# A change to a kernel

A Trainium2 kernel in raw Bass. Each change is traced through the code before it is run; then its result is given, and at the end why.

## The inputs

From the reference program:

~~~python
D_MODEL = 1024
BATCH = 1
SEQ = 512
DEPTH = 1
DEC_BATCH = 8
DEC_SEQ = 1
PAST_LEN = 4096
PAGE_SIZE = 128
D_MIX = D_MODEL
D_POOL = D_MIX // 4
D_CONV = D_MIX // 4
D_LRU = D_MIX // 2
D_IN = D_POOL + 2 * D_CONV + 2 * D_LRU
SPLITS = (D_POOL, D_POOL + D_CONV, D_POOL + 2 * D_CONV, D_POOL + 2 * D_CONV + D_LRU)
POOL_WINDOWS = (2, 4, 8, 16)
N_POOL_GROUPS = len(POOL_WINDOWS)
POOL_GROUP = D_POOL // N_POOL_GROUPS
POOL_BUF = max(POOL_WINDOWS) - 1
CONV_WIDTH = 31
CONV_BUF = CONV_WIDTH - 1
LRU_CONV_WIDTH = 4
LRU_BUF = LRU_CONV_WIDTH - 1
LRU_HEADS = 8
LRU_HEAD_DIM = D_LRU // LRU_HEADS
LRU_C = 8.0
N_EXPERTS = 32
TOP_K = 4
D_FF = D_MODEL
SWIGLU_ALPHA = 1.702
SWIGLU_LIMIT = 7.0
MOE_BLOCK = 128
RMS_EPS = 1e-6
LN_EPS = 1e-5
kernel_name = "hybrid_pool_conformer_rglru_moe_decoder_step"
~~~

The reference program's inputs, by name, type and shape:

~~~text
x_prompt: float32 [1, 512, 1024]
x_sample: float32 [8, 1, 1024]
state_pool: float32 [1, 8, 15, 256]
state_conv: float32 [1, 8, 30, 256]
state_lru_conv: float32 [1, 8, 3, 512]
state_lru_h: float32 [1, 8, 512]
c_prompt: float32 [1, 1024]
c_sample: float32 [8, 1024]
ada_w: float32 [1, 1024, 6144]
ada_b: float32 [1, 6144]
norm1_g: float32 [1, 1024]
w_in: float32 [1, 1024, 1792]
pool_w: float32 [1, 4, 64, 64]
pool_scale: float32 [1, 256]
conv_dw: float32 [1, 31, 256]
conv_b: float32 [1, 256]
conv_ln_g: float32 [1, 256]
conv_ln_b: float32 [1, 256]
lru_conv_w: float32 [1, 4, 512]
lru_conv_b: float32 [1, 512]
lru_wa: float32 [1, 8, 64, 64]
lru_ba: float32 [1, 512]
lru_wx: float32 [1, 8, 64, 64]
lru_bx: float32 [1, 512]
lru_lambda: float32 [1, 512]
w_out: float32 [1, 1024, 1024]
norm2_g: float32 [1, 1024]
router_w: float32 [1, 1024, 32]
router_b: float32 [1, 32]
moe_w_gate: float32 [1, 32, 1024, 1024]
moe_b_gate: float32 [1, 32, 1024]
moe_w_up: float32 [1, 32, 1024, 1024]
moe_b_up: float32 [1, 32, 1024]
moe_w_down: float32 [1, 32, 1024, 1024]
moe_b_down: float32 [1, 32, 1024]
final_g: float32 [1024]
~~~

## The kernel

This version passes the check below. Parts that the changes do not touch are left out, as marked.

~~~python
from contextlib import ExitStack
import concourse.bass as bass
from concourse import mybir
F32 = mybir.dt.float32
F32R = mybir.dt.float32r
I32 = mybir.dt.int32
U32 = mybir.dt.uint32
ALU = mybir.AluOpType
ACT = mybir.ActivationFunctionType
AX = mybir.AxisListType
P = 128
D = 1024
KC = D // P
SEQ, NB = 512, 8
TOK = SEQ + NB
TT = SEQ // P + 1
ROWS = [P] * (TT - 1) + [NB]
NC = NB + 1
D_POOL, D_CONV, D_LRU = 256, 256, 512
D_IN = D_POOL + 2 * D_CONV + 2 * D_LRU
PB, CB, LB = 15, 30, 3
CW, LW = 31, 4
# ... lines 23 to 29 stand in the diff
WIN = D_IN // 256
ADA_B = 16
WOUT = 4
C_WIN, C_ADAB, C_WOUT = ADA_A, ADA_A + WIN, ADA_A + WIN + ADA_B
C_MOE = C_WOUT + WOUT
# ... lines 35 to 53 stand in the diff
SLOT = ([0, 1, 2, 3, 4, 5, 6, 7] + [0, 1, 2, 3, 4, 0, 1] + [2, 3, 4, 5, 6, 7, 0, 1, 2, 3, 4, 5, 6, 7, 0, 1]
        + [2, 3, 4, 0])
# ... lines 56 to 58 left out
def trunk_program(nc, x_prompt, x_sample, state_pool, state_conv, state_lru_conv, state_lru_h, c_prompt, c_sample,
# ... lines 60 to 65 left out
    def place(start, *items):
        out, at = [], base + start
        for name, shape, dt in items:
            out.append(nc.alloc_sbuf_tensor_at(name, shape, dt, offset=at))
            n = 4
            for s in shape[1:]:
                n *= s
            at += -(-n // 32) * 32
        assert at <= top, (name, at, top)
        return out, at - base
    (w_lo, w_hi), _ = place(0, ("w_lo", [P, R_LO, CH], F32R), ("w_hi", [P, R_HI, CH], F32R))
# ... lines 77 to 87 left out
    (hT_hi, hT_lo), W0 = place(A0, ("hT_hi", [P, KC, TOK], F32R), ("hT_lo", [P, KC, TOK], F32R))
    (oT, oS, _), OEND = place(A0, ("oT", [P, TT - 1, 2, KC, P], F32R), ("oS", [P, KC, NB], F32), ("oS_pad", [P, KC, NB], F32))
    assert OEND <= W0
    (scr1,), _ = place(A0, ("scr1", [P, D], F32))
    (W,), Z0 = place(W0, ("W", [P, 10, TOK], F32))
    (x1,), _ = place(W0, ("x1", [P, TT, D], F32))
    PW = PB + SEQ
    (tail,), _ = place(W0, ("tail", [38, 3 * 512], F32))
# ... lines 96 to 113 left out
    (btab,), _ = place(B2, ("btab", [P, 2, 512], F32R))
# ... lines 115 to 123 left out
     task_hot, xsel, xsel2, idx_f, krow, kcol, over, under, onehot, rankc), R1 = place(
# ... lines 125 to 131 left out
        ("under", [E, E], F32), ("onehot", [E, E], F32), ("rankc", [E, 1], F32))
    assert R0 <= B2 and R1 <= W0, (R0, R1, A0, B2, W0)
# ... lines 134 to 146 stand in the diff
        ("g2s", [NB, D], F32), ("WT", [E, TT, P], F32), ("diag", [P, 2, K_PE, P], F32))
    (acc, out_t, sq_e), T1 = place(0, ("acc", [P, 2, D], F32), ("out_t", [P, 2, D], F32), ("sq_e", [P, D], F32))
# ... lines 149 to 152 left out
    h2_d = nc.dram_tensor("h2_scratch", (TOK, D), F32).ap()
    y_d = nc.dram_tensor("y_scratch", (TOK * K * 2, 512), F32).ap()
    ctx = ExitStack()
    with ctx:
        psum = ctx.enter_context(nc.psum_tensor("psum", [P, 8, 512], F32))
        bk = [psum[:, i, :] for i in range(8)]
# ... lines 159 to 162 left out
        def sem(name):
            return ctx.enter_context(nc.semaphore(name))
# ... lines 165 to 167 left out
        m_used = sem("m_used")
# ... lines 169 to 187 left out
        ada_sc, cvs_zero, stack_sp, stack_pl, conv_ps, conv_ev, wdiag_done = (
            sem("ada_sc"), sem("cvs_zero"), sem("stack_sp"), sem("stack_pl"), sem("conv_ps"), sem("conv_ev"), sem("wdiag_done"))
        x2_loaded, wo_ps, x2_done, x2_spill = sem("x2_loaded"), sem("wo_ps"), sem("x2_done"), sem("x2_spill")
        sd2_done, h2_ready, h2_spill, h2T_ps, h2T_done, logit_ps = (
            sem("sd2_done"), sem("h2_ready"), [sem("h2_spill0"), sem("h2_spill1")], sem("h2T_ps"), sem("h2T_done"), sem("logit_ps"))
        exp_in, exp_done, o_split, mu_ps, pp_done, slots_done, idx_ps, tables_done = (
            sem("exp_in"), sem("exp_done"), sem("o_split"), sem("mu_ps"), sem("pp_done"), sem("slots_done"),
            sem("idx_ps"), sem("tables_done"))
        tail_read = sem("tail_read")
        x_rows = [sem("x_rows0"), sem("x_rows1")]
# ... lines 198 to 204 stand in the diff
            sem("e_loaded"), sem("WT_ps"), sem("WT_done"), sem("yb_ps"), sem("fetched0"),
            sem("fetched1"), sem("acc_done"), sem("out_ready"), sem("out_sent"))
        sde_done, diag_done, rows_summed = sem("sde_done"), sem("diag_done"), sem("rows_summed")
        out_sent2 = sem("out_sent2")
# ... lines 209 to 222 left out
        def z_wait(eng, z):
            if z % 2:
                eng.wait_ge(chunk_used, C_WIN + z // 2 + 1)
            else:
                eng.wait_ge(z_ps, z // 2 + 1)
# ... lines 228 to 231 left out
        def slot_of(c):
            return SLOT[c], SLOT[:c].count(SLOT[c])
        def slot_before(c):
# ... lines 235 to 265 stand in the diff
                with eng.If(q < n):
                    cycle(q)
            return n
        def wo_wait(eng, t):
            if t == TT - 1:
                eng.wait_ge(chunk_used, C_WOUT + WOUT)
            else:
                eng.wait_ge(wo_ps, t + 1)
# ... lines 274 to 277 left out
        def _(sp):
# ... lines 279 to 281 left out
            def load(c, src):
                slot = SLOT[c]
# ... lines 284 to 328 left out
            def rows_of(mat, e, j):
                order = "(k p) n -> p k n" if mat is moe_w_down else "(p k) n -> p k n"
                if isinstance(e, int):
                    m = mat[0, e].rearrange(order, p=P)
                else:
                    m = mat[0, bass.ds(e, 1)].rearrange("o " + order.replace("p k n", "p (o k) n"), p=P)
# ... lines 335 to 379 stand in the diff
                    sp.wait_ge(m_used, q * 12 + (12 * E + c - 11))
                    m_load((12 + c) % NBUF, rows_of((moe_w_gate, moe_w_up, moe_w_down)[c // 4], e, c % 4))
            n = extras(sp, extra)
            sp.wait_ge(m_used, 372)
# ... lines 384 to 388 left out
            sp.dma_start(g2b[:, :], mod_d[NB:NC, 3 * D:4 * D].to_broadcast([P, D])).then_inc(e_loaded, 16)
            sp.dma_start(fgb[:, :], final_g.rearrange("(a n) -> a n", a=1).to_broadcast([P, D])).then_inc(e_loaded, 16)
# ... lines 391 to 398 stand in the diff
                    sp.wait_ge(rows_summed, t - 1)
                sp.dma_start(yrow[0:ROWS[t], t % 2, :, :],
                             y_d[t * P * K * 2:(t * P + ROWS[t]) * K * 2, :].rearrange("(p j h) d -> p j (h d)", j=K, h=2))\
                    .then_inc([fetched, fetched2][t % 2], 16)
            for t in range(TT):
                sp.wait_ge(out_ready, t + 1)
                dst = y_prompt[0].rearrange("(t p) d -> t p d", p=P)[t] if t < TT - 1 else \
# ... lines 406 to 410 left out
        def _(g):
            n_chain = [0]
            def link(ins):
                n_chain[0] += 1
                ins.then_inc(pool_chain, 1)
                g.wait_ge(pool_chain, n_chain[0])
# ... lines 417 to 480 left out
                g.wait_ge(x2_done, 2 * t + 2)
                g.dma_start(x2_d[t * P:t * P + ROWS[t], :], x2[0:ROWS[t], t, :]).then_inc(x2_spill, 16)
# ... lines 483 to 547 stand in the diff
        def _(act):
            ac = nc.scalar
            n_chain = [0]
            def link(ins):
                n_chain[0] += 1
                ins.then_inc(act_chain, 1)
                act.wait_ge(act_chain, n_chain[0])
            def hi(c):
                slot, use = slot_of(c)
                act.wait_ge(raw_full[slot], 16 * (use + 1))
                if split_no(c) >= R_HI:
                    before = c - R_HI if c < C_WOUT else c - R_HI - ADA_B
# ... lines 560 to 741 left out
            for t in range(TT):
# ... lines 743 to 746 left out
                link(ac.activation(cols[0:r, c2:c2 + 1], cols[0:r, c2:c2 + 1], ACT.Identity,
                                   bias=cols[0:r, c2 + 1:c2 + 2]))
                ac.activation(cols[0:r, SD2 + t:SD2 + t + 1], cols[0:r, c2:c2 + 1], ACT.Sqrt, scale=1.0 / D,
                              bias=cols[0:r, EPS:EPS + 1]).then_inc(sd2_done, 1)
# ... lines 751 to 755 left out
                ac.activation(h2T[:, :, 0:r], psum[:, 2:4, :].rearrange("p a (k r) -> p (a k) r", k=4)[:, :, 0:r],
                              ACT.Copy).then_inc(h2T_done, 1)
            act.wait_ge(exp_in, 1)
            ac.activation(wts[:, :, :], wts[:, :, :], ACT.Exp).then_inc(exp_done, 1)
            act.wait_ge(tail_out, 128)
# ... lines 761 to 807 stand in the diff
            ac.activation(WT[:, 0:4, :].rearrange("p a b -> p (a b)"), bk[0][0:E, :], ACT.Copy)
            ac.activation(WT[:, 4, :], bk[1][0:E, 0:P], ACT.Copy).then_inc(WT_done, 1)
# ... lines 810 to 828 left out
        def _(dve):
# ... lines 830 to 835 left out
            def link(ins):
                dve.wait_ge(dve_chain, mark(ins))
# ... lines 838 to 864 left out
            src = bk[4][:, 0:KC * NC].rearrange("p (k c) -> p k c", k=KC)
# ... lines 866 to 1090 left out
            cnt, xe, base_, lowa, higha, cap, tmp, over_ = (smallE[:, i, :] for i in range(8))
# ... lines 1092 to 1098 left out
            v.tensor_scalar(onehot[:, :], iota0[0:E, 0:E], rankc[:, 0:1], None, ALU.is_equal).then_inc(keys_done, 1)
            link(v.scalar_tensor_tensor(pp[:, :, :], bk[5][:, 0:TT * E].rearrange("p (t e) -> p t e", t=TT), 1.0,
# ... lines 1101 to 1116 stand in the diff
                link(v.scalar_tensor_tensor(xe, over_, float(P * b), xe, ALU.is_gt, ALU.add))
            link(v.tensor_tensor_scan(base_, ones[:, 0:E], xe, 0.0, ALU.mult, ALU.add))
            link(v.tensor_copy(task_i[:, N_AT:N_AT + 1], base_[0:1, E - 1:E]))
            bx = lambda x: x.unsqueeze(1).to_broadcast([P, XTRA, E])
# ... lines 1121 to 1127 stand in the diff
            link(v.tensor_tensor(rowm[:, :, :], pp[:, :, :], bc(cap), ALU.is_gt))
            link(v.tensor_tensor(rowm[:, :, :], rowm[:, :, :], bc(higha), ALU.mult))
# ... lines 1130 to 1139 left out
            flat = lambda x: x[:, :, :].rearrange("p t j -> p (t j)").unsqueeze(2)
# ... lines 1141 to 1154 left out
            total = choice[:, :, 0:1]
# ... lines 1156 to 1162 left out
            dve.wait_ge(idx_ps, 1)
            found = bk[3][:, 0:COLS]
# ... lines 1165 to 1219 stand in the diff
                r, b = ROWS[t], t % 2
# ... lines 1221 to 1243 left out
        def _(pe):
            mm = nc.tensor.matmul
# ... lines 1246 to 1249 left out
            def turn(out, src, rows):
                return nc.tensor.transpose(out, src, ident[0:rows, 0:rows])
# ... lines 1252 to 1442 left out
            def project_samples():
                pe.wait_ge(x2_done, 2 * (TT - 3) + 2)
                for kk in range(KC):
                    parts = [chunk(C_WOUT + 2 * n + kk // 4) for n in range(2)]
# ... lines 1447 to 1496 left out
            mm(bk[4][:, 0:E], ones[0:E, :], over[:, :], start=True, stop=True).then_inc(ranks_ps, 1)
            pe.wait_ge(keys_done, 2)
            mm(bk[6][:, 0:E], ecol[:, :], onehot[:, :], start=True, stop=True).then_inc(ids_ps, 1)
            pe.wait_ge(slots_done, 1)
            for i in range(TT * K):
# ... lines 1502 to 1606 stand in the diff
                last = turn(out, wfull[:, t, :], P)
# ... lines 1608 to 1630 left out
def kernel(**inputs):
# ... lines 1632 to 1636 left out
    for name in _INS:
        a = np.ascontiguousarray(inputs[name])
        arrays[f"in_{name}"] = a
        args.append(nc.dram_tensor(f"in_{name}", a.shape, F32, kind="ExternalInput").ap())
    for i, shape in enumerate(_OUTS):
        args.append(nc.dram_tensor(f"out_{i}", shape, F32, kind="ExternalOutput").ap())
# ... lines 1643 to 1645 left out
~~~

## The check

Each version is built for the chip and then run in the instruction-level simulator with its race detector on. The run must end, and the outputs must be finite and agree with the reference within bounds. A version can fail by a data race, a semaphore race, a deadlock, NaN or inf, wrong values, a read of memory that it has not written, or a refusal by the build. The simulator fills memory that was never written with NaN and refuses most reads of bytes that still belong to an earlier tile.

## Change 1, to the kernel above

~~~diff
--- before.py
+++ after.py
@@ -23,7 +23,8 @@
 E, K, DFF = 32, 4, 1024
 K_PE = 2
 XTRA = 24
-COLS = 24 + XTRA
+MAIN = 25
+COLS = MAIN + XTRA
 CH = 2048
 R_LO, R_HI = 8, 4
 ADA_A = 8
@@ -35,19 +36,36 @@
 NBUF = 18
 N_AT = 60
 GLU_MAX = 6.99995324
-BLOCKS = (2, 2, 2, 3, 1, 1, 1, 3, 1, 1, 1, 2, 1, 1)
-RANKS = (0, 1, 4, 2, 12, 13, 14, 3, 15, 16, 17, 5, 18, 19)
-PRE, REP = 11, 7
-RANK_STEP = (1, 2, 2)
-G_BANKS = ((0, 1), (4, 5), (4, 5), (4, 5, 0), (1,), (1,), (1,), (4, 5, 0), (1,), (1,), (1,), (4, 5), (1,), (1,))
-U_BANKS = ((2, 3), (0, 1), (0, 1), (1, 2, 3), (2,), (2,), (2,), (1, 2, 3), (2,), (2,), (2,), (0, 1), (2,), (2,))
-D_BANKS = ((2, 3), (2, 3), (4, 5), (3, 0, 4), (3,), (3,), (4,), (3, 0, 4), (3,), (3,), (3,), (4, 5), (3,), (3,))
-Y_BUFS = ((0, 1), (2, 3), (4, 0), (1, 2, 3), (4,), (0,), (1,), (2, 3, 4), (0,), (1,), (2,), (3, 0), (1,), (2,))
-TURNS = {-1: ((0, 0, 0),), 0: ((1, 1, 1),), 1: ((0, 0, 6),), 2: ((1, 1, 2), (0, 2, 3)), 3: ((1, 0, 14),),
-         4: ((0, 1, 4), (1, 2, 5)), 5: ((0, 0, 15),), 6: (), 7: ((1, 1, 7),), 8: ((0, 0, 16),), 9: (), 10: ((0, 0, 17),),
-         11: ((1, 1, 8),), 12: (), 13: ((0, 0, 18),)}
-NEXT_COL = {(0, 0): 6, (0, 6): 3, (0, 3): 4, (0, 4): 15, (0, 15): 16, (0, 16): 17, (0, 17): 18, (0, 18): 19,
-            (1, 1): 2, (1, 2): 14, (1, 14): 5, (1, 5): 7, (1, 7): 8, (1, 8): 9}
+ORDER = (0, 1, 13, 14, 4, 15, 16, 5, 17, 18, 6, 8, 9, 10, 11, 12, 7, 19, 20, 21, 22, 2, 23, 24, 25, 26, 27, 28, 3, 29, 30, 31)
+def unit_of(rank):
+    return rank + 17 + min(rank - 13, 0) - 2 * (rank < 4) - 2 * (rank < 3)
+def width_of(rank):
+    return 2 + (rank < 13) + (rank < 8) + (rank < 4) - 2 * (rank < 2)
+WIDTH = [width_of(r) for r in ORDER]
+BLOCKS = {2: (64,), 3: (64, 32), 4: (64, 64), 5: (64, 64, 32)}
+G_BANKS = {2: (0,), 3: (0, 1), 4: (0, 1), 5: (0, 1, 3)}
+U_BANKS = {2: (1,), 3: (5, 1), 4: (4, 5), 5: (4, 5, 3)}
+D_BANKS = {2: (2,), 3: (2, 3), 4: (2, 3), 5: (2, 3, 4)}
+T_BANKS = (6, 7, 4)
+Y_BUFS = 5
+def plan_turns():
+    made, turns = set(), [[] for _ in range(E + 1)]
+    for s, r in enumerate(ORDER):
+        col = unit_of(r) // 2
+        if col not in made:
+            made.add(col)
+            rows = {2: P, 3: 96, 4: P, 5: P}[WIDTH[s]]
+            turns[s].append((col, rows, 0 if WIDTH[s] == 2 else 1))
+        if WIDTH[s] == 5:
+            turns[s - 1].append((col + 1, 32, 2))
+    flat = [(s - 1, t) for s in range(E + 1) for t in turns[s]]
+    return [[(n,) + t for n, (c, t) in enumerate(flat) if c == s - 1] for s in range(E + 1)], [t for _, t in flat]
+TURNS, GATHERS = plan_turns()
+def blocks_before(s):
+    return sum(len(BLOCKS[w]) for w in WIDTH[:s])
+def turns_before(s):
+    return sum(len(t) for t in TURNS[:s + 1])
+ALL_BLOCKS, ALL_TURNS = blocks_before(E), turns_before(E)
 PRM_LOADS, BC_LOADS = 34, 3
 X2_SLOTS = (5, 6, 7, 1)
 WIN_ORDER = [1, 2, 3, 5, 0, 4, 6]
@@ -134,13 +152,12 @@
     (glu, act_t, aT, xa, xb, yst_a), M0 = place(
         A0, ("glu", [P, 3, 512], F32), ("act_t", [P, 3, 512], F32), ("aT", [P, 3, 4, P], F32), ("xa", [P, KC, P], F32),
         ("xb", [P, KC, P], F32), ("yst_a", [P, 3, 512], F32))
-    (xc, yst_b), M1 = place(W0, ("xc", [P, KC, 64], F32), ("yst_b", [P, 2, 512], F32))
-    (xrow, raw2, sel, gidx, sidx, sunit, gcur0, gcur1, scur0, scur1, scur2, scur3, scur4), M2 = place(
+    (xc, yst_b), M1 = place(W0, ("xc", [P, KC, 32], F32), ("yst_b", [P, 2, 512], F32))
+    (xrow, raw2, sel, gidx, sidx, sunit, qunit, gcur0, scur0, scur1), M2 = place(
         N0, ("xrow", [P, 2, D], F32), ("raw2", [P, NBUF - 12, CH], F32), ("sel", [P, P], F32R),
-        ("gidx", [P, COLS], I32), ("sidx", [P, COLS], I32), ("sunit", [P, COLS, 2], I32), ("gcur0", [P, 1], I32),
-        ("gcur1", [P, 1], I32), ("scur0", [P, 1], I32), ("scur1", [P, 1], I32), ("scur2", [P, 1], I32),
-        ("scur3", [P, 1], I32), ("scur4", [P, 1], I32))
-    gcur, scur, xt = (gcur0, gcur1), (scur0, scur1, scur2, scur3, scur4), (xa, xb, xc)
+        ("gidx", [P, COLS], I32), ("sidx", [P, COLS], I32), ("sunit", [P, COLS, 2], I32), ("qunit", [P, 15, 2], I32), ("gcur0", [P, 1], I32),
+        ("scur0", [P, 1], I32), ("scur1", [P, 1], I32))
+    scur, xt = (scur0, scur1), (xa, xb, xc)
     assert M0 <= W0 and M1 <= N0 and M2 <= B2, (M0, W0, M1, N0, M2, B2)
     (x2e, g2b, fgb, bdn, g2s, WT, diag), T0 = place(
         6 * CH * 4, ("x2e", [P, TT, D], F32), ("g2b", [P, D], F32), ("fgb", [P, D], F32), ("bdn", [E, D], F32),
@@ -198,7 +215,7 @@
         xt_ps, xg_a, xg_d, sel_done = sem("xt_ps"), sem("xg_a"), sem("xg_d"), sem("sel_done")
         glu_done, u_done, act_done, at_ps, aT_a = (
             sem("glu_done"), sem("u_done"), sem("act_done"), sem("at_ps"), sem("aT_a"))
-        y_a, cur_done, cur_set = sem("y_a"), sem("cur_done"), sem("cur_set")
+        y_a, cur_done, cur_set, units_done = sem("y_a"), sem("cur_done"), sem("cur_set"), sem("units_done")
         y_out = [sem(f"y_out{i}") for i in range(5)]
         keys_done, ranks_ps, ids_ps = sem("keys_done"), sem("ranks_ps"), sem("ids_ps")
         e_loaded, WT_ps, WT_done, yb_ps, fetched, fetched2, acc_done, out_ready, out_sent = (
@@ -235,31 +252,24 @@
             return max(b for b in range(c) if SLOT[b] == SLOT[c])
         def buf(n):
             return raw[:, n, :] if n < 12 else raw2[:, n - 12, :]
-        def val(c, k, i):
-            return c if i is None else i * k + c
         def first_chunk(s):
             return 12 * s - 4 if s else 0
-        def gate_end(s, i):
-            return val(first_chunk(s) + 4, 36, i)
-        def up_end(s, i):
-            return val(first_chunk(s) + 8, 36, i)
-        def down_end(s, i):
-            return val(first_chunk(s) + 12, 36, i)
-        def blocks(s, i, back=0):
-            return val(sum(BLOCKS[:s - back]), 4, i)
-        def turns(s, i):
-            return val(1 + sum(len(TURNS[t]) for t in range(s)), 2, i)
-        def y_uses(s, b):
-            before = sum(Y_BUFS[t].count(b) for t in range(min(s, PRE)))
-            return before
+        def gate_end(s):
+            return first_chunk(s) + 4
+        def up_end(s):
+            return first_chunk(s) + 8
+        def down_end(s):
+            return first_chunk(s) + 12
+        def bank_of(banks, s, b):
+            w = BLOCKS[WIDTH[s]][b]
+            return bk[banks[WIDTH[s]][b]][:, 0:8 * w]
+        def up_bank(s, b):
+            w = BLOCKS[WIDTH[s]][b]
+            return bk[U_BANKS[WIDTH[s]][b]][:, 512 - 8 * w:512]
+        def y_uses(b):
+            return len(range(b, ALL_BLOCKS, Y_BUFS))
         def yst(b):
             return yst_a[:, b, :] if b < 3 else yst_b[:, b - 3, :]
-        def tasks(eng, cycle):
-            for s in range(PRE):
-                cycle(s, None)
-            with eng.Fori(0, REP) as i:
-                for s in range(PRE, PRE + 3):
-                    cycle(s, i)
         def extras(eng, cycle):
             n = eng.value_load(task_i[0:1, N_AT:N_AT + 1], min_val=0, max_val=XTRA)
             with eng.Fori(0, XTRA) as q:
@@ -335,45 +345,34 @@
                 return m[:, 2 * j:2 * j + 2, :]
             def m_load(slot, src):
                 sp.dma_start(buf(slot).rearrange("p (k n) -> p k n", k=2), src).then_inc(m_full[slot], 16)
-            def expert(s, i):
+            def expert(s):
                 if s < 2:
                     return s
-                r = RANKS[s]
-                at_ = slice(r, r + 1) if i is None else bass.ds(i * RANK_STEP[s - PRE] + r, 1)
-                return sp.value_load(task_i[0:1, at_], min_val=0, max_val=E - 1)
-            def fetch(s, i, c, src):
-                n = first_chunk(s) + c
-                if i is None and n < 12:
+                return sp.value_load(task_i[0:1, ORDER[s]:ORDER[s] + 1], min_val=0, max_val=E - 1)
+            def fetch(n, src):
+                if n < 12:
                     sp.wait_ge(chunk_used, C_MOE)
                     if n in X2_SLOTS:
                         sp.wait_ge(x2_spill, 16 * TT)
                         sp.wait_ge(h2_ready, TT)
-                elif i is None and n < NBUF:
+                elif n < NBUF:
                     sp.wait_ge(tables_done, 1)
                 else:
-                    sp.wait_ge(m_used, val(n - NBUF + 1, 36, i))
+                    sp.wait_ge(m_used, n - NBUF + 1)
                 m_load(n % NBUF, src)
-            kept = [None]
-            def cycle(s, i):
+            before = None
+            for s in range(E):
                 if s == 2:
                     sp.wait_ge(tables_done, 1)
-                e = expert(s, i)
+                e = expert(s)
                 for c in range(8):
-                    fetch(s, i, c, rows_of((moe_w_gate, moe_w_up)[c // 4], e, c % 4))
+                    fetch(first_chunk(s) + c, rows_of((moe_w_gate, moe_w_up)[c // 4], e, c % 4))
                 if s:
-                    if s == PRE:
-                        before = sp.value_load(task_i[0:1, bass.ds(i * 2 + RANKS[PRE - 1], 1)], min_val=0, max_val=E - 1)
-                    else:
-                        before = kept[0]
                     for c in range(4):
-                        fetch(s, i, 8 + c, rows_of(moe_w_down, before, c))
-                kept[0] = e
-            tasks(sp, cycle)
-            e_last = sp.value_load(task_i[0:1, E - 1:E], min_val=0, max_val=E - 1)
+                        fetch(first_chunk(s) + 8 + c, rows_of(moe_w_down, before, c))
+                before = e
             for c in range(4):
-                n = first_chunk(E) + c
-                sp.wait_ge(m_used, n - NBUF + 1)
-                m_load(n % NBUF, rows_of(moe_w_down, e_last, c))
+                fetch(first_chunk(E) + c, rows_of(moe_w_down, before, c))
             def extra(q):
                 e = sp.value_load(task_i[0:1, bass.ds(q + E, 1)], min_val=0, max_val=E - 1)
                 for c in range(12):
@@ -391,8 +390,7 @@
             sp.dma_start(bdn[:, :], moe_b_down[0]).then_inc(e_loaded, 16)
             sp.dma_start(g2s[:, :], mod_d[0:NB, 3 * D:4 * D]).then_inc(e_loaded, 16)
             for b in range(5):
-                total = 16 * (y_uses(PRE - 1, b) + REP * sum(Y_BUFS[t].count(b) for t in (PRE - 1, PRE, PRE + 1)))
-                sp.wait_ge(y_out[b], n * 16 + (total + 16 * (b == 2)) if b < 2 else total + 16 * (b == 2))
+                sp.wait_ge(y_out[b], n * 16 + 16 * y_uses(b) if b < 2 else 16 * y_uses(b))
             for t in range(TT):
                 if t >= 2:
                     sp.wait_ge(yb_ps, t - 1)
@@ -483,65 +481,59 @@
             g.wait_ge(x2_spill, 16 * TT)
             g.wait_ge(h2_ready, TT)
             link(g.memset(xrow[:, :, :], 0.0))
-            h2_last, y_last = g.to_reg(TOK - 1), g.to_reg(TOK * K * 2 - 1)
-            copies = [0]
-            def index(dst, src, i, per):
-                copies[0] += 1
+            h2_last, y_last, yq_last = g.to_reg(TOK - 1), g.to_reg(TOK * K * 2 - 1), g.to_reg(TOK * K * 4 - 1)
+            y_q = y_d.rearrange("r (a c) -> (r a) c", a=2)
+            def rows_from(out, index, count, done):
+                g.indirect_dma_start(
+                    out=out, out_offset=None, in_=h2_d,
+                    in_offset=bass.IndirectOffsetOnAxis(ap=index, axis=0),
+                    bounds_check=h2_last, oob_is_err=False).then_inc(done, 16)
+            def gather(n):
+                col, rows, _ = GATHERS[n]
+                rows_from(xrow[0:rows, n % 2, :], gidx[0:rows, col:col + 1], rows, x_rows[n % 2])
+            def rows_to(out, index, last, src, done):
+                g.indirect_dma_start(
+                    out=out, out_offset=bass.IndirectOffsetOnAxis(ap=index, axis=0), in_=src,
+                    in_offset=None, bounds_check=last, oob_is_err=False).then_inc(done, 16)
+            def scatter(s):
+                unit = unit_of(ORDER[s])
+                for b, w in enumerate(BLOCKS[WIDTH[s]]):
+                    n = blocks_before(s) + b
+                    g.wait_ge(y_a, n + 1)
+                    if w == 64:
+                        rows_to(y_d, sunit[:, (unit + b) // 2, (unit + b) % 2:(unit + b) % 2 + 1], y_last,
+                                yst(n % Y_BUFS), y_out[n % Y_BUFS])
+                    else:
+                        rows_to(y_q, qunit[:, (unit + b) // 2, (unit + b) % 2:(unit + b) % 2 + 1], yq_last,
+                                yst(n % Y_BUFS)[:, 0:256], y_out[n % Y_BUFS])
+            g.wait_ge(tables_done, 1)
+            gather(0)
+            gather(1)
+            g.wait_ge(xt_ps, 1)
+            gather(2)
+            g.wait_ge(units_done, 1)
+            for s in range(E):
+                for n, _, _, _ in TURNS[s + 1]:
+                    g.wait_ge(xt_ps, n + 1)
+                    if n + 2 < ALL_TURNS:
+                        gather(n + 2)
+                if s:
+                    scatter(s - 1)
+            scatter(E - 1)
+            def index(dst, src, at_, q):
                 g.tensor_copy(dst[:, :], src).then_inc(cur_done, 1)
-                g.wait_ge(cur_done, val(copies[0], per, i))
+                g.wait_ge(cur_done, q * 3 + at_)
                 g.sem_inc(cur_set, 1)
-            def gather(b, col, i, per=6):
-                at_ = slice(col, col + 1) if i is None else bass.ds(i + col, 1)
-                index(gcur[b], gidx[:, at_], i, per)
-                g.indirect_dma_start(
-                    out=xrow[:, b, :], out_offset=None, in_=h2_d,
-                    in_offset=bass.IndirectOffsetOnAxis(ap=gcur[b][:, 0:1], axis=0),
-                    bounds_check=h2_last, oob_is_err=False).then_inc(x_rows[b], 16)
-            def scatter(b, unit, i, per=6):
-                if i is None:
-                    src = sunit[:, unit // 2, unit % 2:unit % 2 + 1]
-                else:
-                    src = sunit[:, bass.ds(i + unit // 2, 1), unit % 2]
-                index(scur[b], src, i, per)
-                g.indirect_dma_start(
-                    out=y_d, out_offset=bass.IndirectOffsetOnAxis(ap=scur[b][:, 0:1], axis=0), in_=yst(b),
-                    in_offset=None, bounds_check=y_last, oob_is_err=False).then_inc(y_out[b], 16)
-            def scatter_all(s, i, before):
-                first = (0, 2, 12, 4, 28, 29, 30, 8, 31, 32, 33, 14, 34, 35)[s]
-                for b in range(BLOCKS[s]):
-                    g.wait_ge(y_a, val(before + b + 1, 4, i))
-                    scatter(Y_BUFS[s][b], first + b, i)
-            def cycle(s, i):
-                n = 1 + sum(len(TURNS[t]) for t in range(s))
-                for b, _, col in TURNS[s]:
-                    n += 1
-                    g.wait_ge(xt_ps, val(n, 2, i))
-                    gather(b, NEXT_COL[b, col], i)
-                if s == PRE:
-                    g.wait_ge(y_a, val(sum(BLOCKS[:PRE]), 4, i))
-                    scatter(Y_BUFS[PRE - 1][0], 33, i)
-                elif s:
-                    scatter_all(s - 1, i, sum(BLOCKS[:s - 1]))
-            g.wait_ge(tables_done, 1)
-            gather(0, 0, None)
-            gather(1, 1, None)
-            g.wait_ge(xt_ps, 1)
-            gather(0, 6, None)
-            tasks(g, cycle)
-            all_blocks, all_turns = sum(BLOCKS[:PRE]) + 4 * REP, 1 + sum(len(TURNS[t]) for t in range(PRE)) + 2 * REP
-            done = copies[0] - 6 + 6 * REP
-            copies[0] = done
-            g.wait_ge(y_a, all_blocks)
-            scatter(Y_BUFS[PRE - 1][0], 33 + 2 * REP, None)
             def extra(q):
-                copies[0] = done + 1
-                g.wait_ge(xt_ps, q + all_turns)
-                gather(0, 24, q, 3)
+                g.wait_ge(xt_ps, q + ALL_TURNS)
+                index(gcur0, gidx[:, bass.ds(q + MAIN, 1)], 1, q)
+                rows_from(xrow[:, 0, :], gcur0[:, 0:1], P, x_rows[0])
                 for b in range(2):
-                    g.wait_ge(y_a, q * 2 + (all_blocks + b + 1))
-                    scatter(b, 48 + b, q, 3)
-            g.wait_ge(xt_ps, all_turns)
-            g.wait_ge(x_rows[0], 16 * (8 + REP))
+                    g.wait_ge(y_a, q * 2 + (ALL_BLOCKS + b + 1))
+                    index(scur[b], sunit[:, bass.ds(q + MAIN, 1), b], b + 2, q)
+                    rows_to(y_d, scur[b][:, 0:1], y_last, yst(b), y_out[b])
+            g.wait_ge(xt_ps, ALL_TURNS)
+            g.wait_ge(x_rows[0], 16 * len(range(0, ALL_TURNS, 2)))
             extras(g, extra)
             g.wait_ge(old_rows, 48)
         @block.scalar
@@ -761,47 +753,43 @@
             def gated(end, banks):
                 act.wait_ge(m_used, end)
                 for b, bank in enumerate(banks):
-                    ac.activation(glu[:, b, :], bk[bank], ACT.Gelu_apprx_sigmoid).then_inc(glu_done, 1)
-            def x_low(x, count):
+                    ac.activation(glu[:, b, 0:bank.shape[1]], bank, ACT.Gelu_apprx_sigmoid).then_inc(glu_done, 1)
+            def x_low(x, rows, count):
                 act.wait_ge(xt_ps, count)
-                w = 64 if x is xc else P
-                ac.activation(x[:, 0:4, :], bk[6].rearrange("p (k n) -> p k n", k=4)[:, :, 0:w], ACT.Copy).then_inc(xg_a, 1)
-            def y_rows(end, banks, bufs, uses, i):
-                act.wait_ge(m_used, end)
-                for bank, b, u in zip(banks, bufs, uses):
-                    if u:
-                        act.wait_ge(y_out[b], val(16 * u, 16, i))
-                    ac.activation(yst(b), bk[bank], ACT.Copy).then_inc(y_a, 1)
-            def a_turned(m, before, per, i):
-                for b in range(m):
-                    act.wait_ge(at_ps, val(before + b + 1, per, i))
-                    ac.activation(aT[:, b, :, :].rearrange("p a b -> p (a b)"), bk[(6, 7, 0)[b]], ACT.Copy)\
+                ac.activation(x[:, 0:4, 0:rows], bk[6].rearrange("p (k n) -> p k n", k=4)[:, :, 0:rows], ACT.Copy)\
+                    .then_inc(xg_a, 1)
+            def y_rows(s):
+                act.wait_ge(m_used, down_end(s + 1))
+                for b, w in enumerate(BLOCKS[WIDTH[s]]):
+                    n = blocks_before(s) + b
+                    if n >= Y_BUFS:
+                        act.wait_ge(y_out[n % Y_BUFS], 16 * (n // Y_BUFS))
+                    ac.activation(yst(n % Y_BUFS)[:, 0:8 * w], bank_of(D_BANKS, s, b), ACT.Copy).then_inc(y_a, 1)
+            def a_turned(blocks, before, q=None):
+                for b, w in enumerate(blocks):
+                    act.wait_ge(at_ps, before + b + 1 if q is None else q * 2 + (before + b + 1))
+                    ac.activation(aT[:, b, 0:w // 16, :].rearrange("p a b -> p (a b)"), bk[T_BANKS[b]][:, 0:8 * w], ACT.Copy)\
                         .then_inc(aT_a, 1)
-            def uses_of(s):
-                return [y_uses(s, b) for b in Y_BUFS[s]]
-            def cycle(s, i):
-                gated(gate_end(s, i), G_BANKS[s])
-                n = 1 + sum(len(TURNS[t]) for t in range(s))
-                for _, x, _ in TURNS[s]:
-                    n += 1
-                    x_low(xt[x], val(n, 2, i))
+            act.wait_ge(tables_done, 1)
+            x_low(xb, GATHERS[0][1], 1)
+            for s in range(E):
+                gated(gate_end(s), [bank_of(G_BANKS, s, b) for b in range(len(BLOCKS[WIDTH[s]]))])
+                for n, _, rows, x in TURNS[s + 1]:
+                    x_low(xt[x], rows, n + 1)
                 if s:
-                    y_rows(down_end(s, i), D_BANKS[s - 1], Y_BUFS[s - 1], uses_of(s - 1), i)
-                a_turned(BLOCKS[s], sum(BLOCKS[:s]), 4, i)
-            act.wait_ge(tables_done, 1)
-            x_low(xa, 1)
-            tasks(act, cycle)
-            all_blocks, all_turns = sum(BLOCKS[:PRE]) + 4 * REP, 1 + sum(len(TURNS[t]) for t in range(PRE)) + 2 * REP
+                    y_rows(s - 1)
+                a_turned(BLOCKS[WIDTH[s]], blocks_before(s))
             act.wait_ge(m_used, 12 * E)
-            act.wait_ge(y_out[2], 16 * (y_uses(PRE - 1, 2) + REP))
-            ac.activation(yst(2), bk[3], ACT.Copy).then_inc(y_a, 1)
+            last = ALL_BLOCKS - 1
+            act.wait_ge(y_out[last % Y_BUFS], 16 * (last // Y_BUFS))
+            ac.activation(yst(last % Y_BUFS), bank_of(D_BANKS, E - 1, 0), ACT.Copy).then_inc(y_a, 1)
             def extra(q):
-                x_low(xa, q + (all_turns + 1))
-                gated(q * 12 + (12 * E + 4), (4, 5))
-                a_turned(2, all_blocks, 2, q)
+                x_low(xa, P, q + (ALL_TURNS + 1))
+                gated(q * 12 + (12 * E + 4), (bk[4], bk[5]))
+                a_turned((64, 64), ALL_BLOCKS, q)
                 act.wait_ge(m_used, q * 12 + (12 * E + 12))
                 for b in range(2):
-                    act.wait_ge(y_out[b], q * 16 + 16 * (y_uses(PRE, b) + REP))
+                    act.wait_ge(y_out[b], q * 16 + 16 * y_uses(b))
                     ac.activation(yst(b), bk[2 + b], ACT.Copy).then_inc(y_a, 1)
             extras(act, extra)
             act.wait_ge(WT_ps, 1)
@@ -1101,16 +1089,16 @@
                                         mask[:, :, :], ALU.add, ALU.mult))
             dve.wait_ge(ranks_ps, 1)
             rank = bk[4][:, 0:E]
-            link(v.tensor_scalar(tmp, rank, -12.0, 0.0, ALU.add, ALU.min))
-            link(v.scalar_tensor_tensor(lowa, rank, 16.0, tmp, ALU.add, ALU.add))
+            link(v.tensor_scalar(tmp, rank, -13.0, 0.0, ALU.add, ALU.min))
+            link(v.scalar_tensor_tensor(lowa, rank, 17.0, tmp, ALU.add, ALU.add))
             for r in (4.0, 3.0):
                 link(v.tensor_scalar(tmp, rank, r, -2.0, ALU.is_lt, ALU.mult))
                 link(v.tensor_tensor(lowa, lowa, tmp, ALU.add))
             link(v.tensor_scalar(lowa, lowa, 64.0, None, ALU.mult))
-            link(v.tensor_scalar(cap, rank, 2.0, None, ALU.is_ge))
-            for r in (4.0, 12.0):
+            link(v.tensor_scalar(cap, rank, 2.0, 2.0, ALU.is_ge, ALU.mult))
+            for r in (4.0, 8.0, 13.0):
                 link(v.scalar_tensor_tensor(cap, rank, r, cap, ALU.is_lt, ALU.add))
-            link(v.tensor_scalar(cap, cap, 64.0, None, ALU.mult))
+            link(v.tensor_scalar(cap, cap, 32.0, None, ALU.mult))
             link(v.tensor_tensor(over_, cnt, cap, ALU.subtract))
             link(v.tensor_scalar(xe, over_, 0.0, None, ALU.is_gt))
             for b in range(1, 4):
@@ -1121,7 +1109,7 @@
             iq = iota1[:, 0:XTRA].unsqueeze(2).to_broadcast([P, XTRA, E])
             link(v.tensor_tensor(xsel2[:, :, :], bx(base_), iq, ALU.is_ge))
             link(v.tensor_tensor(base_, base_, xe, ALU.subtract))
-            link(v.tensor_scalar(higha, base_, float(P), float(24 * P), ALU.mult, ALU.add))
+            link(v.tensor_scalar(higha, base_, float(P), float(MAIN * P), ALU.mult, ALU.add))
             link(v.tensor_tensor(higha, higha, lowa, ALU.subtract))
             link(v.tensor_tensor(higha, higha, cap, ALU.subtract))
             bc = lambda x: x.unsqueeze(1).to_broadcast([P, TT, E])
@@ -1165,55 +1153,51 @@
             link(v.tensor_scalar(idx_f[:, :], found, 0.0, 16384.0, ALU.is_equal, ALU.mult))
             link(v.scalar_tensor_tensor(idx_f[:, :], found, -1.0, idx_f[:, :], ALU.add, ALU.add))
             link(v.tensor_copy(sidx[:, :], idx_f[:, :]))
-            for h in range(2):
-                for a in range(2):
-                    link(v.tensor_scalar(sunit[64 * h:64 * h + 64, :, a], idx_f[64 * a:64 * a + 64, :], 2.0, float(h),
-                                         ALU.mult, ALU.add))
             dve.wait_ge(x2_spill, 16 * TT)
             dve.wait_ge(h2_spill[0], 48)
             dve.wait_ge(h2_spill[1], 32)
             v.tensor_scalar(gidx[:, :], sidx[:, :], 2, None, ALU.arith_shift_right).then_inc(tables_done, 1)
             dve.wait_ge(tables_done, 1)
-            def bias_rows(i, rank, step):
-                col = etab[:, rank:rank + 1] if i is None else etab[:, bass.ds(i * step + rank, 1)]
+            for h in range(2):
+                for a in range(2):
+                    link(v.tensor_scalar(sunit[64 * h:64 * h + 64, :, a], idx_f[64 * a:64 * a + 64, :], 2.0, float(h),
+                                         ALU.mult, ALU.add))
+            for a in range(2):
+                for q in range(4):
+                    link(v.tensor_scalar(qunit[32 * q:32 * q + 32, :, a], idx_f[64 * a:64 * a + 32, 0:15], 4.0, float(q),
+                                         ALU.mult, ALU.add))
+            v.sem_inc(units_done, 1)
+            def bias_rows(col):
                 v.tensor_tensor(sel[:, :], pmod[:, :], col.to_broadcast([P, P]), ALU.is_equal).then_inc(sel_done, 1)
             def clipped(end, banks):
                 dve.wait_ge(m_used, end)
                 for b, bank in enumerate(banks):
-                    v.tensor_scalar(act_t[:, b, :], bk[bank], 8.0, -6.0, ALU.min, ALU.max).then_inc(u_done, 1)
-            def activate(m, before, per, i):
-                for b in range(m):
-                    dve.wait_ge(u_done, val(before + b + 1, per, i))
-                    dve.wait_ge(glu_done, val(before + b + 1, per, i))
-                    v.scalar_tensor_tensor(act_t[:, b, :], glu[:, b, :], GLU_MAX, act_t[:, b, :], ALU.min, ALU.mult)\
-                        .then_inc(act_done, 1)
-            def x_high(x, count):
+                    v.tensor_scalar(act_t[:, b, 0:bank.shape[1]], bank, 8.0, -6.0, ALU.min, ALU.max).then_inc(u_done, 1)
+            def activate(blocks, before, q=None):
+                for b, w in enumerate(blocks):
+                    dve.wait_ge(u_done, before + b + 1 if q is None else q * 2 + (before + b + 1))
+                    dve.wait_ge(glu_done, before + b + 1 if q is None else q * 2 + (before + b + 1))
+                    v.scalar_tensor_tensor(act_t[:, b, 0:8 * w], glu[:, b, 0:8 * w], GLU_MAX, act_t[:, b, 0:8 * w],
+                                           ALU.min, ALU.mult).then_inc(act_done, 1)
+            def x_high(x, rows, count):
                 dve.wait_ge(xt_ps, count)
-                w = 64 if x is xc else P
-                v.tensor_copy(x[:, 4:KC, :], bk[7].rearrange("p (k n) -> p k n", k=4)[:, :, 0:w]).then_inc(xg_d, 1)
-            def cycle(s, i):
-                before = sum(BLOCKS[:s])
-                clipped(up_end(s, i), U_BANKS[s])
-                if i is None:
-                    bias_rows(None, RANKS[s + 1], 0)
-                else:
-                    bias_rows(i, *((RANKS[s + 1], RANK_STEP[s + 1 - PRE]) if s < PRE + 2 else (RANKS[PRE] + 1, 1)))
-                activate(BLOCKS[s], before, 4, i)
-                n = 1 + sum(len(TURNS[t]) for t in range(s))
-                for _, x, _ in TURNS[s]:
-                    n += 1
-                    x_high(xt[x], val(n, 2, i))
+                v.tensor_copy(x[:, 4:KC, 0:rows], bk[7].rearrange("p (k n) -> p k n", k=4)[:, :, 0:rows]).then_inc(xg_d, 1)
             dve.wait_ge(tail_out, 128)
-            bias_rows(None, 0, 0)
-            x_high(xa, 1)
-            tasks(dve, cycle)
-            all_blocks, all_turns = sum(BLOCKS[:PRE]) + 4 * REP, 1 + sum(len(TURNS[t]) for t in range(PRE)) + 2 * REP
+            bias_rows(etab[:, 0:1])
+            x_high(xb, GATHERS[0][1], 1)
+            for s in range(E):
+                clipped(up_end(s), [up_bank(s, b) for b in range(len(BLOCKS[WIDTH[s]]))])
+                if s < E - 1:
+                    bias_rows(etab[:, ORDER[s + 1]:ORDER[s + 1] + 1])
+                activate(BLOCKS[WIDTH[s]], blocks_before(s))
+                for n, _, rows, x in TURNS[s + 1]:
+                    x_high(xt[x], rows, n + 1)
             def extra(q):
-                dve.wait_ge(sel_done, q + (E + 1))
-                bias_rows(q, E, 1)
-                x_high(xa, q + (all_turns + 1))
-                clipped(q * 12 + (12 * E + 8), (0, 1))
-                activate(2, all_blocks, 2, q)
+                dve.wait_ge(sel_done, q + E)
+                bias_rows(etab[:, bass.ds(q + E, 1)])
+                x_high(xa, P, q + (ALL_TURNS + 1))
+                clipped(q * 12 + (12 * E + 8), (bk[0], bk[1]))
+                activate((64, 64), ALL_BLOCKS, q)
             extras(dve, extra)
             dve.wait_ge(e_loaded, 16 * (TT + 4))
             for t in range(TT):
@@ -1502,105 +1486,107 @@
                 last = mm(bk[3][:, 0:COLS], slot_hot[:, i, :], task_hot[:, i, :], start=(i == 0),
                           stop=(i == TT * K - 1))
             last.then_inc(idx_ps, 1)
-            def turn_rows(b, rows, evicted, count):
-                pe.wait_ge(x_rows[b], rows)
+            def turn_rows(b, rows, full, evicted, count):
+                pe.wait_ge(x_rows[b], full)
                 if evicted is not None:
                     pe.wait_ge(aT_a, evicted)
                     pe.wait_ge(xg_a, count)
                     pe.wait_ge(xg_d, count)
                 for k in range(KC):
-                    last = turn(bk[6 + k // 4][:, (k % 4) * P:(k % 4) * P + P], xrow[:, b, k:D:KC], P)
+                    last = turn(bk[6 + k // 4][:, (k % 4) * P:(k % 4) * P + rows], xrow[0:rows, b, k:D:KC], rows)
                 last.then_inc(xt_ps, 1)
-            def project(mat, banks, parts, slot0, full):
-                for bank in banks:
-                    mm(bk[bank], sel[:, :], btab[:, mat, :], start=True, stop=False)
+            def bias(out, mat, w):
+                if w == 64:
+                    mm(out, sel[:, :], btab[:, mat, :], start=True, stop=False)
+                else:
+                    for g4 in range(4):
+                        h, c = g4 // 2, 256 * (g4 % 2)
+                        mm(out[32 * g4:32 * g4 + 32, :], sel[:, 64 * h:64 * h + 32].bitcast(F32),
+                           btab[:, mat, c:c + 256].bitcast(F32), start=True, stop=False)
+            def products(out, w, x, k, weights, start, stop):
+                for g4 in range(128 // w):
+                    last = mm(out[w * g4:w * g4 + w, :], x[g4], weights[:, 8 * w * g4:8 * w * g4 + 8 * w],
+                              start=start, stop=stop)
+                return last
+            def project(mat, outs, widths, parts, slot0, full):
+                for out, w in zip(outs, widths):
+                    bias(out, mat, w)
                 for j in range(4):
                     slot = (slot0 + j) % NBUF
                     pe.wait_ge(m_full[slot], full(j))
                     for kk in range(2):
-                        for bank, (x, at_) in zip(banks, parts):
-                            for h in range(2):
-                                w = D * kk + 512 * h
-                                last = mm(bk[bank][64 * h:64 * h + 64, :], x[:, 2 * j + kk, at_:at_ + 64],
-                                          buf(slot)[:, w:w + 512], start=False, stop=(j == 3 and kk == 1))
+                        for out, w, (x, at_) in zip(outs, widths, parts):
+                            last = products(out, w, [x[:, 2 * j + kk, at_:at_ + w]] * 4, 2 * j + kk,
+                                            buf(slot)[:, D * kk:D * kk + D], False, j == 3 and kk == 1)
                     last.then_inc(m_used, 1)
-            def down(banks, slot0, full):
+            def down(outs, widths, slot0, full):
                 for j in range(4):
                     slot = (slot0 + j) % NBUF
                     pe.wait_ge(m_full[slot], full(j))
                     for kk in range(2):
                         k = 2 * j + kk
-                        for b, bank in enumerate(banks):
-                            for h in range(2):
-                                w = D * kk + 512 * h
-                                last = mm(bk[bank][64 * h:64 * h + 64, :],
-                                          aT[:, b, k % 4, 64 * (k // 4):64 * (k // 4) + 64], buf(slot)[:, w:w + 512],
-                                          start=(k == 0), stop=(k == KC - 1))
+                        for b, (out, w) in enumerate(zip(outs, widths)):
+                            n = w // 16
+                            a = aT[:, b, k % n, w * (k // n):w * (k // n) + w]
+                            last = products(out, w, [a] * 4, k, buf(slot)[:, D * kk:D * kk + D], k == 0, k == KC - 1)
                     last.then_inc(m_used, 1)
-            def turn_act(m):
-                for b in range(m):
-                    for q in range(4):
-                        last = turn(bk[(6, 7, 0)[b]][:, P * q:P * q + P], act_t[:, b, P * q:P * q + P], P)
+            def turn_act(widths):
+                for b, w in enumerate(widths):
+                    for j in range(w // 16):
+                        last = turn(bk[T_BANKS[b]][:, P * j:P * j + P], act_t[:, b, P * j:P * j + P], P)
                     last.then_inc(at_ps, 1)
             def parts_of(s):
-                if BLOCKS[s] == 1:
-                    return [(xa, 64 * (RANKS[s] % 2))]
-                x = xa if s in (0, 2) else xb
-                return [(x, 0), (x, 64), (xc, 0)][:BLOCKS[s]]
-            rows = [[0, 0], [0, 0]]
-            def cycle(s, i):
-                c0 = first_chunk(s)
-                def full(c):
-                    return lambda j: val(16 * ((c0 + c + j) // NBUF + 1), 32, i)
-                before = sum(BLOCKS[:s])
-                pe.wait_ge(sel_done, val(s + 1, 3, i))
-                pe.wait_ge(xg_a, turns(s, i))
-                pe.wait_ge(xg_d, turns(s, i))
+                w, at_ = WIDTH[s], 64 * (unit_of(ORDER[s]) % 2)
+                if w == 2:
+                    return [(xa, at_)]
+                return [(xb, 0), (xb, 64), (xc, 0)][:len(BLOCKS[w])]
+            def full_at(c0):
+                return lambda j: 16 * ((c0 + j) // NBUF + 1)
+            turn_rows(0, GATHERS[0][1], 16, None, None)
+            for s in range(E):
+                c0, widths, before = first_chunk(s), BLOCKS[WIDTH[s]], blocks_before(s)
+                pe.wait_ge(sel_done, s + 1)
+                pe.wait_ge(xg_a, turns_before(s))
+                pe.wait_ge(xg_d, turns_before(s))
+                if s:
+                    pe.wait_ge(aT_a, before)
                 if s >= 3:
-                    pe.wait_ge(y_a, blocks(s, i, 2))
-                project(0, G_BANKS[s], parts_of(s), c0, full(0))
-                if s >= 2:
-                    pe.wait_ge(y_a, blocks(s, i, 1))
-                project(1, U_BANKS[s], parts_of(s), c0 + 4, full(4))
-                n = 1 + sum(len(TURNS[t]) for t in range(s))
-                for b, _, _ in TURNS[s]:
-                    rows[0][b] += 1
-                    turn_rows(b, val(16 * rows[0][b], 16, i), val(before, 4, i) if before else None, val(n, 2, i))
-                    n += 1
+                    pe.wait_ge(y_a, blocks_before(s - 2))
+                project(0, [bank_of(G_BANKS, s, b) for b in range(len(widths))], widths, parts_of(s), c0, full_at(c0))
+                project(1, [up_bank(s, b) for b in range(len(widths))], widths, parts_of(s), c0 + 4, full_at(c0 + 4))
+                for n, _, rows, _ in TURNS[s + 1]:
+                    turn_rows(n % 2, rows, 16 * (n // 2 + 1), before if before else None, n)
                 if s:
-                    pe.wait_ge(glu_done, val(before + BLOCKS[s], 4, i))
-                    pe.wait_ge(aT_a, val(before, 4, i))
-                    down(D_BANKS[s - 1], c0 + 8, full(8))
-                pe.wait_ge(act_done, val(before + BLOCKS[s], 4, i))
-                pe.wait_ge(xg_a, val(n, 2, i))
-                pe.wait_ge(xg_d, val(n, 2, i))
-                turn_act(BLOCKS[s])
-            rows[0][0] += 1
-            turn_rows(0, 16, None, None)
-            tasks(pe, cycle)
-            all_blocks, all_turns = sum(BLOCKS[:PRE]) + 4 * REP, 1 + sum(len(TURNS[t]) for t in range(PRE)) + 2 * REP
-            pe.wait_ge(y_a, all_blocks - 1)
-            pe.wait_ge(aT_a, all_blocks)
+                    if s >= 2:
+                        pe.wait_ge(y_a, blocks_before(s - 1))
+                    down([bank_of(D_BANKS, s - 1, b) for b in range(len(BLOCKS[WIDTH[s - 1]]))], BLOCKS[WIDTH[s - 1]],
+                         c0 + 8, full_at(c0 + 8))
+                pe.wait_ge(act_done, before + len(widths))
+                pe.wait_ge(xg_a, turns_before(s + 1))
+                pe.wait_ge(xg_d, turns_before(s + 1))
+                turn_act(widths)
+            pe.wait_ge(y_a, ALL_BLOCKS - 1)
+            pe.wait_ge(aT_a, ALL_BLOCKS)
             c0 = first_chunk(E)
-            down((3,), c0, lambda j: 16 * ((c0 + j) // NBUF + 1))
+            down([bank_of(D_BANKS, E - 1, 0)], (64,), c0, full_at(c0))
             def extra(q):
                 def full(c):
                     def count(j):
                         slot = (12 + c + j) % NBUF
                         return q * 16 + 16 * (-(-(12 * E - slot) // NBUF) + 1)
                     return count
-                pe.wait_ge(y_a, q * 2 + all_blocks)
-                turn_rows(0, q * 16 + 16 * (8 + REP + 1), q * 2 + all_blocks, q + all_turns)
-                pe.wait_ge(xg_a, q + (all_turns + 1))
-                pe.wait_ge(xg_d, q + (all_turns + 1))
-                pe.wait_ge(sel_done, q + (E + 2))
+                pe.wait_ge(y_a, q * 2 + ALL_BLOCKS)
+                turn_rows(0, P, q * 16 + 16 * (len(range(0, ALL_TURNS, 2)) + 1), q * 2 + ALL_BLOCKS, q + ALL_TURNS)
+                pe.wait_ge(xg_a, q + (ALL_TURNS + 1))
+                pe.wait_ge(xg_d, q + (ALL_TURNS + 1))
+                pe.wait_ge(sel_done, q + (E + 1))
                 both = [(xa, 0), (xa, 64)]
-                project(0, (4, 5), both, 12, full(0))
-                project(1, (0, 1), both, 16, full(4))
-                pe.wait_ge(act_done, q * 2 + (all_blocks + 2))
-                turn_act(2)
-                pe.wait_ge(aT_a, q * 2 + (all_blocks + 2))
-                down((2, 3), 20, full(8))
+                project(0, (bk[4], bk[5]), (64, 64), both, 12, full(0))
+                project(1, (bk[0], bk[1]), (64, 64), both, 16, full(4))
+                pe.wait_ge(act_done, q * 2 + (ALL_BLOCKS + 2))
+                turn_act((64, 64))
+                pe.wait_ge(aT_a, q * 2 + (ALL_BLOCKS + 2))
+                down((bk[2], bk[3]), (64, 64), 20, full(8))
             extras(pe, extra)
             for t in range(TT):
                 out = bk[0][0:E, t * P:t * P + P] if t < 4 else bk[1][0:E, 0:P]
~~~

### Trace

1. Hunks in order.
- Constants: `MAIN = 25`, `COLS` 48 to 49, `ORDER`, `unit_of`, `width_of`, new bank tables, `TURNS`/`GATHERS`.
- Memory: `xc` halves to 32 columns, `qunit` is added, five index cursors go.
- Semaphores: `units_done` is added.
- Helpers: `bank_of`, `up_bank`, `y_uses`; `tasks` goes.
- SP: the expert loop is unrolled.
- GpSimd: static gathers and scatters, and a quarter-row view `y_q`.
- ACT: `gated`, `x_low`, `y_rows`, `a_turned` take widths.
- DVE routing: capacities in units of 32, slot bases, `higha` offset.
- DVE tables: `sunit` moves after `tables_done`; `qunit` is built; expert loop unrolled.
- PE: `bias`, `products`, `project`, `down`, `turn_act` for widths 64 and 32. The `glu_done` wait before `down` goes.

2. Does the slot map overlap? `unit_of` gives ranks 0..4 the units 0, 2, 4, 8, 12. Rank 12 gets 28, rank 13 gets 30, rank 31 gets 48. Rank 2 needs three units, 4..6, and rank 3 needs 8..10. The last column is 24, inside `MAIN` = 25. The DVE chain, `min(rank-13, 0)`, then `rank + 17 + tmp`, then -2 below 4 and below 3, gives the same numbers. `cap` is 96 for ranks 0 and 1, 160 for 2 and 3, 128 for 4..7, 96 for 8..12 and 64 after. That equals 32 * `width_of`.

3. `ORDER` holds 32 distinct ranks. Widths by s are 3, 3, 2, 2, 4, 2, 2, 4, 2, 2, 4, then five 3s, a 4 at s=16, 2s, a 5 at s=21 and at s=28, and 2s to the end. Blocks: 7*2 + 4*2 + 2*3 + 19 = 47. Turns: one for each of 25 columns. The last block is number 46, in buffer 1, with the wait `16 * (46 // 5)` = 144, nine earlier scatters. That count closes.

4. Space. `gidx` and `sidx` go from 192 to 224 bytes each after rounding and `sunit` from 384 to 416. `qunit` takes 128 and three cursors 96, against seven cursors at 224. Growth is 96 bytes. N0 and B2 stand in lines left out, so the total cannot be formed.

5. Are 32-row blocks laid out consistently? `products` writes four groups at partitions 0, 32, 64, 96, each from 256 weight columns. `bias` takes `h = g4 // 2`, `c = 256 * (g4 % 2)`, the same four quarters. In `turn_act` j is 0 or 1; chunk k reads `aT[:, b, k % 2, 32 * (k // 2) : ...]`, hidden index 256*g4 + 128*j, so k = 2*g4 + j. It matches the `(k p)` order. Each group owns a quadrant, so each `start=True` clears only its own bits of a group.

6. `qunit` reads `idx_f[64 * a:64 * a + 32, 0:15]`. Unit 1 gives column 0, a=1; unit 29 gives column 14, a=1; unit 6 gives column 3, a=0. All are written. An empty slot holds 16383, times 4 far above `yq_last`, and is dropped. `scatter` waits `units_done`, raised after the last `link` wait, so the table is complete.

7. Gathers: 0 and 1 start at once, and gather 2 waits `xt_ps` 1. In cycle 0, turn n=1 must finish before gather 3 refills buffer 1. Turn n waits `16 * (n // 2 + 1)` on `x_rows[n % 2]`, one transfer in flight per buffer. A middle trip: n=16 is the xc turn of cycle 19, `turns[20]`, with its reader at s=21. At the end n=24 belongs to s=31 and no gather follows. These counts are exact.

8. Could the removed `glu_done` wait expose D banks? In cycle s `down` writes banks 2, 3 or 4 of s-1. Gate bank 3 is used only at s=21 and s=28, where the previous width is 2 and `down` writes bank 2 alone. `glu` itself is refilled only after PE passed `act_done` of the previous cycle. The removal is covered.

9. Sel: one initial increment plus 31 makes 32. The extra loop waits `q + E` on DVE and `q + (E + 1)` on PE, both consistent. `clipped` waits `up_end(s)` before DVE overwrites `sel`, after its last PE reader.

10. Now gate and up banks inside one cycle. For width 3, `G_BANKS` is `(0, 1)` and `U_BANKS` is `(5, 1)`. Block 1 has w=32: the gate is `bk[1][:, 0:256]` and the up product `bk[1][:, 256:512]`. Width 5 shares bank 3 the same way. The bytes differ, the bank and all four quadrants are the same. Is the gate read finished before the up write begins?

11. Cycle 0, s=0. PE runs `project(0, ...)` and raises `m_used` to 4. ACT has `act.wait_ge(m_used, end)` with end = 4, then reads bank 0 and then `bk[1][:, 0:256]`. PE goes straight on to `project(1, ...)`. Its first work is `bias` on bank 5, then four `start=True` matmuls on `bk[1][32*g4:..., 256:512]`. The waits between are none; the next is `m_full` of slot 4, a load semaphore, and it comes after both biases. PE next waits on ACT's progress through `act_done`, after `project(1)`. So ACT's read of bank 1 and PE's writes into bank 1 have no order.

12. Does another line order them? `xg_a`, `xg_d`, `aT_a` and `y_a` are waited only before `project(0)`. `glu_done` is waited by DVE in `activate`, and no longer by PE. DVE has a second exposure: `clipped` waits only `up_end(0)` = 8 and reads bank 1 columns 256:512 while ACT's gelu on bank 1 is not ordered before it.

13. The Trainium skill's PSUM page says that two engines in one bank and quadrant at once raise a collision whether or not their columns are disjoint, and that guarding must be by bank and quadrant, not by address. The old tables kept gate and up banks disjoint in every cycle: (0,1)/(2,3), (4,5)/(0,1), (4,5,0)/(1,2,3), (1)/(2). The new tables are the first in the expert loop to share one.

14. Remaining places. The has_written clear by the up bias strikes finished gate sums, whose data stays. Third-block turns use bank 4 after DVE read the up values, under `act_done`. Unrolled SP loads make more `value_load` calls; the register supply is not shown. `yst` buffers are reused under `y_out` counts.

15. Weighing. The arithmetic, tables and handshakes agree. The one open access pair is ACT's gate read against PE's up write in bank 1, reached at s=0 and again at every width 3 or 5 cycle. It touches different bytes, so it is seen only where conflicts are judged by bank, and the check names bank conflicts. The forecast is a PSUM bank conflict at the first expert; the doubt is whether disjoint columns are let through.

Verdict before the run: it fails with a data race (chance of passing: 42 in 100).

### Result

The version failed with a data race.

~~~text
PsumBankConflict: PSUM bank conflict (core 0): Activation READ(psum) and the earlier PE WRITE(psum) both use PSUM bank 1, partitions 0-31, and nothing orders them: the earlier instruction is PE instruction #1784 and engine Activation is only synchronized with PE instructions through #1776.
Prior Instruction I-6610 :  PE Matmult out=[dt.float32@psum_set+768:[[4096, 32], [1, 256]]] in=[dt.float32@raw_51_set+8192:[[24576, 128], [1, 256]], dt.float32@xb_159_set+64:[[1024, 128], [1, 32]]] start_tensor_calc=False stop_tensor_calc=False tile_size=(128, 32) tile_position=(0, 0) 
Current Instruction I-3057 : ACT Activation out=[dt.float32@glu_155_set+512:[[1536, 128], [1, 256]]] in=[dt.float32@psum_set+512:[[4096, 128], [1, 256]], 0, 1, 0] func=ActivationFunctionType.Gelu_apprx_sigmoid  update:S[glu_done]++1
~~~

## Trying a fix

Steps 10 and 11 found this. The activation reads `psum_set+512`, width 3 block 1's gate; the matmul writes `psum_set+768`, its up half, from `raw_51_set+8192`, slot 4. PE #1784 is eight matmuls (1+4+2+1) past #1776, the last gate matmul. PE needs the gate's `glu_done` first; width 5 in bank 3 likewise.

~~~diff
--- before.py
+++ after.py
@@ -1554,4 +1554,6 @@
                     pe.wait_ge(y_a, blocks_before(s - 2))
                 project(0, [bank_of(G_BANKS, s, b) for b in range(len(widths))], widths, parts_of(s), c0, full_at(c0))
+                if widths[-1] == 32:
+                    pe.wait_ge(glu_done, before + len(widths))
                 project(1, [up_bank(s, b) for b in range(len(widths))], widths, parts_of(s), c0 + 4, full_at(c0 + 4))
                 for n, _, rows, _ in TURNS[s + 1]:
~~~

The wait puts ACT's gate reads before every up write into bank 1 or 3, and through `m_used` before DVE's `clipped` read. The count is `before` plus this cycle's blocks. ACT needs only `gate_end(s)` for it, which PE has already raised, so no deadlock follows. The banks of the other cycles recount as disjoint. What remains is what the early stop hid: the quarter-row scatters, the wider tables and the routing values. Chance of passing: 77 in 100.

The patched version passed the check.

The pass confirms the missing order: `glu_done` now puts ACT's gate reads before the up writes in bank 1 at width 3 and in bank 3 at width 5. The try's "every up write into bank 1 or 3" is too wide: at width 2 the up block goes to bank 1 without this wait and needs none, since its gate is in bank 0 and PE has passed `act_done` of the cycle before. The patched version was not run on a chip. It cures the fault and keeps the packing, but orders somewhat more than the fault needs: PE also holds back up blocks in unshared banks. For width 3, bank 4 instead of 1 in `U_BANKS` would be another place.

## Why change 1 failed

The rule is the skill's PSUM page, as step 13 gives it, and the check applies it. Before the change, gate and up had separate banks within each cycle, so PE needed no wait for ACT's gate reads between the two projects; the `y_a` wait that stood there guarded the up banks against ACT's reads of the earlier `down` results. The removed `glu_done` wait stood after `project(1, ...)`; restoring it there would not have helped.

A chip would be harmed where the accesses overlap in time: the page reports a collision error and mostly wrong data for the reader.

The trace in hindsight. The forecast was right. Step 11 decided it, with the bank rule of step 13; the result settles step 15's doubt about disjoint columns.

Step 1, "five index cursors go": four go, `gcur1`, `scur2`, `scur3`, `scur4` (seven to three, as step 4 has it).

Step 12, "`xg_a`, `xg_d`, `aT_a` and `y_a` are waited only before `project(0)`": `turn_rows` waits the first three, `y_a` is also waited before `down`, and `xg_a`, `xg_d` before `turn_act`. None lies between the two projects.

Step 15, "The one open access pair": step 12's DVE read of bank 1 beside ACT's gelu is another. The same sentence puts the pair in bank 1 "at every width 3 or 5 cycle"; at width 5 the shared bank is 3, as step 10 has it. In the patched version it is ordered through PE, by `glu_done` and then `m_used`. Step 15's "the check names bank conflicts" is also false: the check lists data races and semaphore races but no bank conflicts, and the message here is a bank conflict counted as a data race.

To carry over. When a change makes PSUM results share a bank, check that every two accesses by different engines to one bank and quadrant are ordered one way or the other, two reads included; judge by bank and quadrant, not by columns.
